# A change to a kernel

A Trainium2 kernel in Tile for eight cores. Each change is traced through the code before it is run; then its result is given, and at the end why.

## The inputs

From the reference program:

~~~python
D_MODEL = 1024
BATCH = 1
SEQ = 256
DEPTH = 2
N_MIXERS = 2
N_CONV_LAYERS = (DEPTH + 1) // 2
N_ATTN_LAYERS = DEPTH // 2
N_HEADS = 16
HEAD_DIM = D_MODEL // N_HEADS
MOBA_BLOCK = 256
MOBA_TOP_K = 3
Q_CHUNK = 64
CONV_WIDTH = 31
D_FF = 4 * D_MODEL
N_MOD = 6
EPS = 1e-6
kernel_name = "hybrid_conv_moba_adaln_trunk"
_drawn_inputs = setup_float32
def setup_float32(seed: int = 0) -> dict:
    key = jax.random.key(0)
    ks = iter(jax.random.split(key, 32))
    nrm = lambda shape, s: jax.random.normal(next(ks), shape, jnp.float32) * s
    D = D_MODEL
    return {
        "x": nrm((BATCH, SEQ, D), 1.0),
        "c": nrm((BATCH, D), 1.0),
        "ada_w": nrm((DEPTH, D, N_MOD * D), 0.5 * D ** -0.5),
        "ada_b": nrm((DEPTH, N_MOD * D), 0.02),
        "mix_norm_g": 1.0 + nrm((DEPTH, D), 0.1),
        "mlp_norm_g": 1.0 + nrm((DEPTH, D), 0.1),
        "conv_w_in": nrm((N_CONV_LAYERS, D, 2 * D), D ** -0.5),
        "conv_b_in": nrm((N_CONV_LAYERS, 2 * D), 0.02),
        "conv_dw": nrm((N_CONV_LAYERS, CONV_WIDTH, D), CONV_WIDTH ** -0.5),
        "conv_dw_b": nrm((N_CONV_LAYERS, D), 0.02),
        "conv_ln_g": 1.0 + nrm((N_CONV_LAYERS, D), 0.1),
        "conv_ln_b": nrm((N_CONV_LAYERS, D), 0.02),
        "conv_w_out": nrm((N_CONV_LAYERS, D, D), D ** -0.5),
        "conv_b_out": nrm((N_CONV_LAYERS, D), 0.02),
        "attn_w_qkv": nrm((N_ATTN_LAYERS, D, 3 * D), D ** -0.5),
        "attn_q_norm_g": 1.0 + nrm((N_ATTN_LAYERS, HEAD_DIM), 0.1),
        "attn_k_norm_g": 1.0 + nrm((N_ATTN_LAYERS, HEAD_DIM), 0.1),
        "attn_w_o": nrm((N_ATTN_LAYERS, D, D), D ** -0.5),
        "mlp_w1": nrm((DEPTH, D, D_FF), D ** -0.5),
        "mlp_w2": nrm((DEPTH, D_FF, D), D_FF ** -0.5),
    }
def setup_float32(seed=0):
    import zlib
    import numpy as np
    out = dict(_drawn_inputs(seed))
    spreads = {}
    factors = {'conv_b_in': 8.0,
     'conv_dw_b': 7.632,
     'conv_ln_b': 8.0,
     'conv_b_out': 8.0,
     'attn_q_norm_g': 8.0,
     'attn_k_norm_g': 6.435}
    for name, (base, spread) in spreads.items():
        noise = np.random.default_rng([zlib.crc32(name.encode()), seed]).standard_normal(out[name].shape)
        drawn = base * np.exp(spread * noise) if base else spread * noise
        out[name] = __import__('jax').numpy.asarray(drawn.astype(out[name].dtype))
    for name, factor in factors.items():
        out[name] = (out[name] * factor).astype(out[name].dtype)
    return out
def setup_inputs():
    return {k: jnp.asarray(v).astype(jnp.bfloat16) for k, v in setup_float32(0).items()}
~~~

## The kernel

This version passes the check below. Lines that stand in the diff are not repeated here, as marked.

~~~python
import numpy as np
import ml_dtypes
import concourse.bass as bass
from concourse import mybir
from concourse.masks import make_identity
BF = mybir.dt.bfloat16
F32 = mybir.dt.float32
ALL = ("core_a", "core_b", "hbm")
A = mybir.ActivationFunctionType
OP = mybir.AluOpType
AX = mybir.AxisListType
ET = mybir.EngineType
G8 = [list(range(8))]
EPS = 1e-6
def input_shard_spec():
    return {
        "c": (None, ALL),
        "ada_w": (None, ALL, None),
        "conv_dw": (None, None, ALL),
        "conv_dw_b": (None, ALL),
        "mlp_w1": (None, None, ALL),
        "mlp_w2": (None, ALL, None),
    }
def _alibi_rows():
    slopes = (2.0 ** (-8.0 * np.arange(1, 17) / 16)).astype(np.float32)
    full = slopes[:, None] * np.arange(256, dtype=np.float32)[None, :]
    parts, rest = [], full.copy()
    for _ in range(3):
        h = rest.astype(ml_dtypes.bfloat16)
        parts.append(h)
        rest = rest - h.astype(np.float32)
    rows = np.stack(parts, 0)
    return np.concatenate([rows[:, :, 0:128], rows], axis=2).reshape(3, 16 * 384)
def kernel(tc, ins, outs):
    nc = tc.nc
    P = 128
    with tc.sbuf_pool(name="sb", bufs=1) as sb, tc.psum_pool(name="psp", bufs=1) as psp:
        with tc.manual_schedule(engines={ET.SP, ET.PE, ET.DVE, ET.Activation, ET.Pool}):
            _emit(tc, nc, ins, outs, sb, psp, P)
def _emit(tc, nc, ins, outs, sb, psp, P):
    V, S, T, G = nc.vector, nc.scalar, nc.tensor, nc.gpsimd
    def tile(shape, dt, name, tag=None):
        return sb.tile(shape, dt, name=name, tag=tag or name)
    cnt = [0]
    def psum(shape, dt, tag):
        cnt[0] += 1
        return psp.tile(shape, dt, tag=tag, name=f"{tag}_{cnt[0]}")
    def exchange(pieces):
        with tc.collective(replica_groups=G8, shared_outs=[d for d, _, _, _ in pieces], sems=len(pieces)) as cc:
            incs = []
            for i, (d, s_, p, kind) in enumerate(pieces):
                incs.append(cc.remote_dma_broadcast_einops(d, s_, remote_sem=cc.sems[i], **{kind: p}))
            for i, (d, _, _, _) in enumerate(pieces):
                cc.wait_inc(cc.sems[i], incs[i], acquire=[d])
    def gate(loads, ev):
        for ld in loads:
# ... lines 57 to 87 stand in the diff
    G.dma_start(out=vb[8:16, :], in_=kp("conv_ln_b"))
    G.dma_start(out=vb[16:24, :], in_=kp("conv_b_out"))
    G.dma_start(out=vb[24:40, :], in_=kp("mlp_norm_g"))
    for i, nme in enumerate(("attn_q_norm_g", "attn_k_norm_g")):
        G.dma_start(out=vb[40 + i:41 + i, :].rearrange("o (h d) -> o h d", h=2), in_=ins[nme][:].unsqueeze(1).to_broadcast([1, 2, 64]))
    cmask = tile([P, P], BF, "cmask")
    G.memset(cmask[:], 0.0)
    G.affine_select(out=cmask[:], in_=cmask[:], compare_op=OP.is_ge, fill=-1e30, base=0,
                    pattern=[[-1, P]], channel_multiplier=1)
    plus8 = tile([P, 96], F32, "plus8")
    V.memset(plus8[:], 0.0)
    for c0 in (8, 32, 56, 80):
        V.memset(plus8[:, c0:c0 + 8], 0.125)
    ones = tile([P, 256], BF, "ones")
    V.memset(ones[:], 1.0)
    onesm = tile([P, P], BF, "onesm")
    V.memset(onesm[:], 1.0 / 1024)
    bones = tile([P, P], BF, "bones")
    V.memset(bones[:], 0.0)
    V.memset(bones[0:64, 0:64], 1.0 / 64)
    V.memset(bones[64:128, 64:128], 1.0 / 64)
    epst = tile([P, 1], F32, "epst")
    V.memset(epst[:], EPS)
    upad = tile([P, 286], BF, "upad")
    V.memset(upad[:, 0:30], 0.0)
    ones3 = tile([3, P], BF, "ones3")
    V.memset(ones3[:], 1.0)
    identf = tile([P, P], F32, "identf")
    V.tensor_copy(out=identf[:], in_=ident[:])
    pw = psum([P, 512], F32, "pW")
    def warm(n):
        for _ in range(n):
            T.matmul(pw[:, 0:256], lhsT=ident[:], rhs=ones[:], start=True, stop=True)
# ... lines 121 to 126 stand in the diff
    table(LNEXP)
    pva = psum([P, 1024], BF, "pA")
    T.transpose(pva[:, 0:112], va[:], ident[0:112, 0:112])
    vac = tile([P, 112], F32, "vac")
    V.tensor_copy(out=vac[:], in_=pva[:, 0:112])
    ab8 = tile([P, 96], F32, "ab8")
    V.scalar_tensor_tensor(out=ab8[:], in0=vac[:, 0:96], scalar=0.125, in1=plus8[:], op0=OP.mult, op1=OP.add)
    mixg = lambda l: vac[:, 96 + l * 8:104 + l * 8]
    pvd = psum([P, 1024], BF, "pB")
    T.transpose(pvd[:, 0:32], vd[:], ident[0:32, 0:32])
    dwc = tile([P, 32], BF, "dwc")
# ... lines 138 to 169 stand in the diff
    kb = tile([3, 768], BF, "kb")
    alibi_d = nc.inline_tensor(_alibi_rows(), name="alibi_rows")
    nc.sync.dma_start(out=kb[:], in_=alibi_d[:, bass.ds(pid * 768, 768)])
# ... lines 173 to 180 stand in the diff
            T.transpose(ptx[k // 4][:, k % 4, t * P:(t + 1) * P], xt[:, t, k * P:(k + 1) * P], ident[:])
    sq = tile([P, 3, 1024], BF, "sqx")
    ssx = tile([P, 3], F32, "ssx")
    rsx = tile([P, 2], F32, "rsx")
    S.activation(out=sq[:, 0, :], in_=xt[:, 0, :], func=A.Square, accum_out=ssx[:, 0:1])
    V.scalar_tensor_tensor(out=sq[:, 1, 0:512], in0=xt[:, 1, 512:1024], scalar=1.0, in1=xt[:, 1, 512:1024], op0=OP.mult, op1=OP.mult, accum_out=ssx[:, 2:3])
    S.activation(out=sq[:, 2, 0:512], in_=xt[:, 1, 0:512], func=A.Square, accum_out=ssx[:, 1:2])
    mods_sum("a")
    amul0 = tile([P, 8], F32, "amul0")
    V.tensor_tensor(out=amul0[:], in0=mod(0, 1), in1=mixg(0), op=OP.mult)
    shb0 = tile([P, 8], BF, "shb0")
    V.tensor_copy(out=shb0[:], in_=mod(0, 0))
    h0 = tile([P, 8, 256], BF, "h0")
    def evac0(k, eng):
        pt = ptx[k // 4][:, k % 4, :]
        if eng is V:
            V.tensor_scalar(out=h0[:, k, :], in0=pt, scalar1=amul0[:, k:k + 1], scalar2=None, op0=OP.mult)
        else:
            S.activation(out=h0[:, k, :], in_=pt, func=A.Copy, scale=amul0[:, k:k + 1])
# ... lines 200 to 210 stand in the diff
    for h in (1, 0):
        if h == 0:
            pg = psum([P, 512], F32, "pF")
            for k in range(8):
                T.matmul(pg[:, 0:256], lhsT=wci[:, k, 1, :], rhs=h0[:, k, :], start=k == 0, stop=k == 7)
            prs = psum([P, 512], F32, "pC")
            for t in range(2):
                T.matmul(prs[:, t * P:(t + 1) * P], lhsT=rsx[:, t:t + 1].to_broadcast([P, P]), rhs=identf[:], start=True, stop=True)
        for k in range(8):
            T.matmul(pcs[:, h:h + 1], lhsT=wci[:, k, h, :], rhs=shb0[:, k:k + 1], start=k == 0, stop=k == 7)
    bi = tile([P, 2], F32, "bi")
    V.tensor_copy(out=bi[:], in_=pvi[:, 0:2])
    cin = tile([P, 2], F32, "cin")
    V.tensor_tensor(out=cin[:, 1:2], in0=pcs[:, 1:2], in1=bi[:, 1:2], op=OP.add)
    rsb0 = tile([P, 256], F32, "rsb0")
    S.copy(out=rsb0[:], in_=prs[:, 0:256])
    pa = psum([P, 512], F32, "pG")
    for k in range(8):
        T.matmul(pa[:, 0:256], lhsT=wci[:, k, 0, :], rhs=h0[:, k, :], start=k == 0, stop=k == 7)
    gs = tile([P, 256], F32, "gs")
    V.tensor_tensor(out=gs[:], in0=pg[:, 0:256], in1=rsb0[:], op=OP.mult)
    sg = tile([P, 256], F32, "sg")
# ... lines 233 to 253 stand in the diff
    V.tensor_copy(out=vbc[:], in_=pvb[:, 0:42])
    lng, lnb, bout = vbc[:, 0:8], vbc[:, 8:16], vbc[:, 16:24]
    mlpg = lambda l: vbc[:, 24 + l * 8:32 + l * 8]
    pxo = psum([P, 8, 32], BF, "pB")
    for k in range(8):
        T.transpose(pxo[:, k, :], xo[:, k * P:(k + 1) * P], ident[0:32, 0:32])
    xres = tile([P, 8, 32], F32, "xres")
# ... lines 261 to 280 stand in the diff
    V.tensor_tensor(out=var[:], in0=psq[:, 0:32], in1=msq[:], op=OP.subtract)
    V.tensor_scalar(out=var[:], in0=var[:], scalar1=0.0, scalar2=None, op0=OP.max)
# ... lines 283 to 290 stand in the diff
    V.tensor_tensor(out=z[:], in0=z[:], in1=cb(lnb), op=OP.add)
    vv = tile([P, 8, 32], BF, "vv")
    S.activation(out=vv[:], in_=z[:], func=A.Silu)
    table(LNEXP)
    def proj_norm(w, rhs, xb, g1, amul, nm, exch):
        g1A = tile([P, 8], F32, "g1A" + nm)
        V.tensor_tensor(out=g1A[:], in0=g1, in1=amul, op=OP.mult)
        xbA = tile([P, 8, 32], F32, "xbA" + nm)
        V.tensor_tensor(out=xbA[:], in0=xb[:], in1=cb(amul), op=OP.mult)
        py = [psum([P, 4, 32], F32, t) for t in ("pG", "pF")]
        xr = tile([P, 8, 32], F32, "x" + nm)
        xa = tile([P, 8, 32], BF, "xa" + nm)
        tmp = tile([P, 8, 32], F32, "tm" + nm)
        for i in range(2):
            for m in range(4 * i, 4 * i + 4):
                for k in range(8):
                    T.matmul(py[i][:, m % 4, :], lhsT=w[:, k, m * P:(m + 1) * P], rhs=rhs[:, k, :], start=k == 0, stop=k == 7)
        for i in range(2):
            s = slice(4 * i, 4 * i + 4)
            V.tensor_tensor(out=tmp[:, s, :], in0=py[i][:], in1=cb(g1A[:, s], 4), op=OP.mult)
            ev = V.tensor_tensor(out=xa[:, s, :], in0=tmp[:, s, :], in1=xbA[:, s, :], op=OP.add)
        for i in range(2):
# ... lines 313 to 319 stand in the diff
        for i in range(2):
            S.activation(out=s2[:, 4 * i:4 * i + 4, :], in_=xr[:, 4 * i:4 * i + 4, :], func=A.Square)
        ps = psum([P, 512], F32, "pE")
# ... lines 323 to 335 stand in the diff
        pr_ = psum([P, 512], F32, tag)
        for m in range(n):
            for k in range(8):
                T.matmul(pr_[:, m:m + 1], lhsT=w(k, m), rhs=shb[:, k:k + 1], start=k == 0, stop=k == 7)
        col = tile([P, n], F32, "col" + nm)
        V.tensor_copy(out=col[:], in_=pr_[:, 0:n])
        return col
    PIECES = ((0, 4), (4, 6), (6, 8))
    def mlp(l, hg, rsb, col, nm, before_out, during):
        hid = tile([P, 4, 256], BF, "hid" + nm)
        pms = [psum([P, 2, 256], F32, t) for t in ("pA", "pB")]
        for kh in range(2):
            for m in range(4):
# ... lines 349 to 360 stand in the diff
        po = [psum([P, 2, 256], F32, t) for t in ("pC", "pD", "pE", "pF")]
        slot = lambda m: po[m % 4][:, m // 4, :]
        def evac(m):
            i = [i for i, (a, b) in enumerate(PIECES) if a <= m < b][0]
            src = slot(m).rearrange("p (s t) -> p s t", s=8)
            dst = hp[i][:, :, m - PIECES[i][0], :]
            if m == 7:
                V.tensor_scalar(out=dst[:, 0:4, :], in0=src[:, 0:4, :], scalar1=g2[:, m:m + 1], scalar2=None, op0=OP.mult)
                return S.activation(out=dst[:, 4:8, :], in_=src[:, 4:8, :], func=A.Copy, scale=g2[:, m:m + 1])
            if m % 2 == 0:
                return S.activation(out=dst, in_=src, func=A.Copy, scale=g2[:, m:m + 1])
            return V.tensor_scalar(out=dst, in0=src, scalar1=g2[:, m:m + 1], scalar2=None, op0=OP.mult)
        for k in range(4):
            for m in range(4):
                T.matmul(slot(m), lhsT=w2[l][:, k, m * P:(m + 1) * P], rhs=hid[:, k, :], start=k == 0, stop=k == 3)
        for m in range(4):
            evac(m)
        for m in range(4, 8):
            for k in range(4):
# ... lines 380 to 391 stand in the diff
    V.tensor_tensor(out=amul1[:], in0=mod(0, 4), in1=mlpg(0), op=OP.mult)
    gb = tile([P, 8], F32, "gb")
    V.tensor_tensor(out=gb[:], in0=mod(0, 2), in1=bout, op=OP.mult)
    xb = tile([P, 8, 32], F32, "xb")
    V.tensor_tensor(out=xb[:], in0=xres[:], in1=cb(gb[:]), op=OP.add)
    cols = {}
    def during1():
        cols[1] = shift_cols(mod(0, 3), lambda k, m: w1[0][:, k, m * P:(m + 1) * P], 4, "1", "pC")
        warm(6)
    x1, hg1, rsb1, ev = proj_norm(wout, vv, xb, mod(0, 2), amul1[:], "1", during1)
    wqkv = tile([P, 8, 3, P], BF, "wqkv")
    def load_qkv(h):
        return nc.sync.dma_start(out=wqkv[:, :, h, :], in_=ins["attn_w_qkv"][0, :, bass.ds(pid * 128 + h * 1024, 128)].rearrange("(k p) n -> p k n", p=P))
# ... lines 405 to 510 stand in the diff
    def during4():
        cols[3] = shift_cols(mod(1, 3), lambda k, m: w1[1][:, k, m * P:(m + 1) * P], 4, "3", "pC")
        warm(6)
# ... lines 514 to 530 stand in the diff
~~~

## The check

Each version is built for the chip and then run in the instruction-level simulator with its race detector on. The run must end, and the outputs must be finite and agree with the reference within bounds. A version can fail by a data race, a semaphore race, a deadlock, NaN or inf, wrong values, a read of memory that it has not written, or a refusal by the build. The simulator fills memory that was never written with NaN and refuses most reads of bytes that still belong to an earlier tile. Tile gives a tile its slot at its first write; tiles of one tag take their slots in the order in which the code first writes them, while other ready work may be reordered; a deadlock over slots is found when the kernel is built. The race detector takes semaphore waits and drains, with what follows from them, as order. Queue order serves between TensorE's matmuls and transposes, except in the row-tile case below; on another engine it does not order a compute instruction's write after an earlier compute instruction's read, whatever the distance. It also counts as data races, when nothing orders them, two engines on one PSUM bank and 32-partition quadrant, reads included; two matmuls from different row tiles of one tiling mode into one bank and quadrant; and two Pool instructions in which different Q7 cores both read or both write the same 16 partitions, the cores being counted from each operand's start partition. A wait on an engine's compute instruction covers its earlier compute instructions. Most reads of SBUF or PSUM bytes last written under another tensor's name are refused, padding included.

## Change 1, to the kernel above

~~~diff
--- before.py
+++ after.py
@@ -57,31 +57,31 @@
             tc.add_manual_dep(ld.ins, ev.ins.name, mybir.DependencyInfo(mybir.DependencyClass.Sync, mybir.DependencyReason.DATA), reason="pace loads")
     table = S.preload_act_table_set
     SILU, LNEXP, SIGM = "silu_and_others", "natural_log_exp_and_others", "sigmoid_and_others"
-    ct = tile([P, 1], BF, "ct")
-    nc.sync.dma_start(out=ct[:], in_=ins["c"][0].rearrange("(p o) -> p o", o=1))
     adaw = tile([P, 2, 6144], BF, "adaw")
     def load_ada(l, j0, j1):
         return nc.sync.dma_start(out=adaw[:, l, j0 * P:j1 * P], in_=ins["ada_w"][l, :, j0 * P:j1 * P])
     load_ada(0, 0, 16)
+    ct = tile([P, 1], BF, "ct")
+    S.dma_start(out=ct[:], in_=ins["c"][0].rearrange("(p o) -> p o", o=1))
     va = tile([112, P], BF, "va")
-    S.dma_start(out=va[0:96, :], in_=ins["ada_b"][:].rearrange("l (k p) -> (l k) p", p=P))
-    S.dma_start(out=va[96:112, :], in_=ins["mix_norm_g"][:].rearrange("l (k p) -> (l k) p", p=P))
+    nc.sync.dma_start(out=va[0:96, :], in_=ins["ada_b"][:].rearrange("l (k p) -> (l k) p", p=P))
     vd = tile([32, P], BF, "vd")
     S.dma_start(out=vd[0:31, :], in_=ins["conv_dw"][0])
+    S.dma_start(out=vd[31:32, :], in_=ins["conv_dw_b"][:])
+    S.dma_start(out=va[96:112, :], in_=ins["mix_norm_g"][:].rearrange("l (k p) -> (l k) p", p=P))
     xt = tile([P, 2, 1024], BF, "xt")
     for t in range(2):
         nc.sync.dma_start(out=xt[:, t, :], in_=ins["x"][0, t * P:(t + 1) * P, :])
     pid = nc.sync.partition_id()
-    vi = tile([2, P], BF, "vi")
-    nc.sync.dma_start(out=vi[:], in_=ins["conv_b_in"][0].rearrange("(h c) -> h c", h=2)[:, bass.ds(pid * 128, 128)])
     wci = tile([P, 8, 2, P], BF, "wci")
     def load_ci(q, h):
         src = ins["conv_w_in"][0].rearrange("(k p) (h n) -> p k h n", p=P, h=2)
         return nc.sync.dma_start(out=wci[:, 4 * q:4 * q + 4, h, :], in_=src[:, 4 * q:4 * q + 4, h, bass.ds(pid * 128, 128)])
     load_ci(0, 1)
+    vi = tile([2, P], BF, "vi")
+    nc.sync.dma_start(out=vi[:], in_=ins["conv_b_in"][0].rearrange("(h c) -> h c", h=2)[:, bass.ds(pid * 128, 128)])
     ident = tile([P, P], BF, "ident")
     make_identity(nc, ident[:])
-    G.dma_start(out=vd[31:32, :], in_=ins["conv_dw_b"][:])
     vb = tile([48, P], BF, "vb")
     kp = lambda nme: ins[nme][:].rearrange("l (k p) -> (l k) p", p=P)
     G.dma_start(out=vb[0:8, :], in_=kp("conv_ln_g"))
@@ -121,6 +121,7 @@
     def rsqrt(out, in_):
         S.activation(out=out, in_=in_, func=A.Ln, bias=epst[0:in_.shape[0], :])
         return S.activation(out=out, in_=out, func=A.Exp, scale=-0.5)
+    warm(12)
     table(SILU)
     cond = tile([P, 1], BF, "cond")
     S.activation(out=cond[:], in_=ct[:], func=A.Silu)
@@ -138,32 +139,34 @@
     V.tensor_copy(out=dwc[:], in_=pvd[:, 0:32])
     dwb = tile([P, 1], F32, "dwb")
     V.tensor_copy(out=dwb[:], in_=pvd[:, 31:32])
-    dg = tile([P, 31, P], BF, "dg")
+    dg = tile([P, 20, P], BF, "dg")
+    dg2 = tile([P, 11, P], BF, "dg2")
     def diag(j0, j1):
         V.tensor_tensor(out=dg[:, j0:j1, :], in0=ident[:].unsqueeze(1).to_broadcast([P, j1 - j0, P]),
                         in1=dwc[:, j0:j1].unsqueeze(2).to_broadcast([P, j1 - j0, P]), op=OP.mult)
     mods = tile([P, 96], F32, "mods")
     mod = lambda l, j: mods[:, l * 48 + j * 8:l * 48 + j * 8 + 8]
     mparts = {}
-    def gemv(name, l, j0, j1, tag):
-        n = j1 - j0
+    def gemv(name, cols, tag):
+        c0, c1 = cols
+        n = c1 - c0
         pm = psum([P, 512], F32, tag)
-        for j in range(n):
-            T.matmul(pm[:, j:j + 1], lhsT=adaw[:, l, (j0 + j) * P:(j0 + j + 1) * P], rhs=cond[:], start=True, stop=True)
-        c0 = l * 48 + j0
+        for i, c in enumerate(range(c0, c1)):
+            l, j = c // 48, c % 48
+            T.matmul(pm[:, i:i + 1], lhsT=adaw[:, l, j * P:(j + 1) * P], rhs=cond[:], start=True, stop=True)
         part = tile([P, n], F32, "mp" + name)
-        ev = V.tensor_tensor(out=part[:], in0=pm[:, 0:n], in1=ab8[:, c0:c0 + n], op=OP.add)
+        ev = V.tensor_tensor(out=part[:], in0=pm[:, 0:n], in1=ab8[:, c0:c1], op=OP.add)
         allp = tile([P, 8, n], F32, "ma" + name)
-        mparts[name] = (part, allp, c0, n)
-        exchange([(allp[:], part[:], "R p f -> S p R f", "repeat")])
-        return ev
+        mparts[name] = (allp, c0, n)
+        return (allp[:], part[:], "R p f -> S p R f", "repeat"), ev
     def mods_sum(name):
-        _, allp, c0, n = mparts[name]
+        allp, c0, n = mparts[name]
         V.tensor_reduce(out=mods[:, c0:c0 + n], in_=allp[:].rearrange("p r f -> p f r"), axis=AX.X, op=OP.add)
-    diag(0, 4)
-    ev = gemv("a", 0, 0, 16, "pC")
-    loads = [load_ci(1, 1), load_ci(0, 0), load_ci(1, 0)]
-    gate(loads[:1], ev)
+    diag(0, 2)
+    piece, ev = gemv("a", (0, 16), "pC")
+    exchange([piece])
+    lds = [load_ci(1, 1), load_ci(0, 0), load_ci(1, 0)]
+    gate(lds[:1], ev)
     load_ada(0, 16, 40)
     xo = tile([32, 1024], BF, "xo")
     nc.sync.dma_start(out=xo[:], in_=ins["x"][0, bass.ds(pid * 32, 32), :])
@@ -173,8 +176,10 @@
     wout = tile([P, 8, 1024], BF, "wout", "wo")
     def load_k(dst, src, q, n):
         return nc.sync.dma_start(out=dst[:, q * n:(q + 1) * n, :], in_=src.rearrange("(k p) n -> p k n", p=P)[:, q * n:(q + 1) * n, :])
-    for q in range(2):
-        load_k(wout, ins["conv_w_out"][0], q, 2)
+    for q in range(5):
+        load_k(wout, ins["conv_w_out"][0], q, 1)
+    G.tensor_tensor(out=dg2[:], in0=ident[:].unsqueeze(1).to_broadcast([P, 11, P]),
+                    in1=dwc[:, 20:31].unsqueeze(2).to_broadcast([P, 11, P]), op=OP.mult)
     ptx = [psum([P, 4, 256], BF, "pD"), psum([P, 4, 256], BF, "pE")]
     for t in range(2):
         for k in range(8):
@@ -200,11 +205,14 @@
     evac0(0, V)
     V.tensor_tensor(out=ssx[:, 1:2], in0=ssx[:, 1:2], in1=ssx[:, 2:3], op=OP.add)
     rl_ = tile([P, 2], F32, "rlx")
+    evac0(1, S)
+    evac0(3, S)
     S.activation(out=rl_[:], in_=ssx[:, 0:2], func=A.Ln, bias=epst[:], scale=1.0 / 1024)
     S.activation(out=rsx[:], in_=rl_[:], func=A.Exp, scale=-0.5)
     table(SIGM)
-    for k, e in ((1, V), (2, V), (3, V), (4, V), (5, S), (6, V), (7, S)):
-        evac0(k, e)
+    for k in (2, 4, 5, 6, 7):
+        evac0(k, V)
+    diag(2, 11)
     pvi = psum([P, 1024], BF, "pA")
     T.transpose(pvi[:, 0:2], vi[:], ident[0:2, 0:2])
     pcs = psum([P, 512], F32, "pB")
@@ -233,21 +241,27 @@
     S.activation(out=sg[:], in_=gs[:], func=A.Sigmoid, bias=cin[:, 1:2])
     table(LNEXP)
     V.tensor_tensor(out=cin[:, 0:1], in0=pcs[:, 0:1], in1=bi[:, 0:1], op=OP.add)
-    diag(4, 16)
     as_ = tile([P, 256], F32, "as_")
     V.tensor_tensor(out=as_[:], in0=pa[:, 0:256], in1=rsb0[:], op=OP.mult)
     V.scalar_tensor_tensor(out=upad[:, 30:286], in0=as_[:], scalar=cin[:, 0:1], in1=sg[:], op0=OP.add, op1=OP.mult)
-    diag(16, 31)
-    pc = psum([P, 512], F32, "pD")
-    for j in range(31):
-        T.matmul(pc[:, 0:256], lhsT=dg[:, j, :], rhs=upad[:, j:j + 256], start=j == 0, stop=j == 30)
+    diag(11, 20)
     u2 = tile([P, 256], BF, "u2")
     ut = tile([P, 8, 32], BF, "ut")
-    V.tensor_scalar(out=u2[:, 0:128], in0=pc[:, 0:128], scalar1=dwb[:], scalar2=None, op0=OP.add)
-    ev = S.activation(out=u2[:, 128:256], in_=pc[:, 128:256], func=A.Identity, bias=dwb[:])
-    exchange([(ut[:], u2[:].rearrange("p (s t) -> p s t", s=8), "R p S t -> S p R t", "rearrange")])
-    loads = [load_k(wout, ins["conv_w_out"][0], q, 2) for q in range(2, 4)]
-    gate(loads[:1], ev)
+    for hf in range(2):
+        t0 = 128 * hf
+        pc = psum([P, 512], F32, ("pD", "pE")[hf])
+        for j in range(31):
+            w = dg[:, j, :] if j < 20 else dg2[:, j - 20, :]
+            T.matmul(pc[:, 0:128], lhsT=w, rhs=upad[:, t0 + j:t0 + j + 128], start=j == 0, stop=j == 30)
+        if hf == 0:
+            V.tensor_scalar(out=u2[:, 0:128], in0=pc[:, 0:128], scalar1=dwb[:], scalar2=None, op0=OP.add)
+        else:
+            evu = S.activation(out=u2[:, 128:256], in_=pc[:, 0:128], func=A.Identity, bias=dwb[:])
+    piece, ev = gemv("b", (16, 40), "pC")
+    exchange([(ut[:], u2[:].rearrange("p (s t) -> p s t", s=8), "R p S t -> S p R t", "rearrange"), piece])
+    gate([load_k(wout, ins["conv_w_out"][0], 5, 1)], evu)
+    lds = [load_k(wout, ins["conv_w_out"][0], q, 1) for q in (6, 7)]
+    gate(lds[:1], ev)
     pvb = psum([P, 1024], BF, "pA")
     T.transpose(pvb[:, 0:42], vb[0:42, :], ident[0:42, 0:42])
     vbc = tile([P, 42], F32, "vbc")
@@ -261,20 +275,21 @@
     V.tensor_copy(out=xres[:], in_=pxo[:])
     qkg = tile([P, 1], F32, "qkg")
     V.scalar_tensor_tensor(out=qkg[:], in0=vbc[:, 40:41], scalar=0.125, in1=vbc[:, 41:42], op0=OP.mult, op1=OP.mult)
-    gemv("b", 0, 16, 40, "pC")
-    w1 = [tile([P, 8, 512], BF, f"w1_{l}", "w1") for l in range(2)]
-    w2 = [tile([P, 4, 1024], BF, f"w2_{l}", "w2") for l in range(2)]
+    w1 = [tile([P, 8, 512], BF, "w1_0", "w1")]
+    w2 = [tile([P, 4, 1024], BF, "w2_0", "w2")]
     [load_k(w1[0], ins["mlp_w1"][0], q, 4) for q in range(2)]
     bc = lambda ap, n=8: ap.unsqueeze(1).to_broadcast([P, n, 32])
     cb = lambda ap, n=8: ap.unsqueeze(2).to_broadcast([P, n, 32])
     usq = tile([P, 8, 32], BF, "usq")
     V.tensor_tensor(out=usq[:], in0=ut[:], in1=ut[:], op=OP.mult)
-    pmean = psum([P, 512], F32, "pE")
+    d = tile([P, 8, 32], F32, "d")
+    pmean = psum([P, 512], F32, "pG")
     for k in range(8):
         T.matmul(pmean[:, 0:32], lhsT=onesm[:], rhs=ut[:, k, :], start=k == 0, stop=k == 7)
     psq = psum([P, 512], F32, "pF")
     for k in range(8):
         T.matmul(psq[:, 0:32], lhsT=onesm[:], rhs=usq[:, k, :], start=k == 0, stop=k == 7)
+    V.tensor_tensor(out=d[:], in0=ut[:], in1=bc(pmean[:, 0:32]), op=OP.subtract)
     msq = tile([P, 32], F32, "msq")
     S.activation(out=msq[:], in_=pmean[:, 0:32], func=A.Square)
     var = tile([P, 32], F32, "var")
@@ -283,8 +298,6 @@
     rln = tile([P, 32], F32, "rln")
     rsqrt(rln[:], var[:])
     table(SILU)
-    d = tile([P, 8, 32], F32, "d")
-    V.tensor_tensor(out=d[:], in0=ut[:], in1=bc(pmean[:, 0:32]), op=OP.subtract)
     V.tensor_tensor(out=d[:], in0=d[:], in1=cb(lng), op=OP.mult)
     z = tile([P, 8, 32], F32, "z")
     V.tensor_tensor(out=z[:], in0=d[:], in1=bc(rln[:]), op=OP.mult)
@@ -313,7 +326,7 @@
             s = slice(4 * i, 4 * i + 4)
             V.tensor_tensor(out=xr[:, s, :], in0=py[i][:], in1=cb(g1[:, s], 4), op=OP.mult)
             V.tensor_tensor(out=xr[:, s, :], in0=xr[:, s, :], in1=xb[:, s, :], op=OP.add)
-        hg, rsb = stats_send(xr, xa, nm, exch)
+        hg, rsb, ev = stats_send(xr, xa, nm, exch)
         return xr, hg, rsb, ev
     def stats_send(xr, xa, nm, during):
         s2 = tile([P, 8, 32], BF, "s2" + nm)
@@ -323,13 +336,13 @@
         for k in range(8):
             T.matmul(ps[:, 0:32], lhsT=onesm[:], rhs=s2[:, k, :], start=k == 0, stop=k == 7)
         rr = tile([P, 32], F32, "rr" + nm)
-        rsqrt(rr[:], ps[:, 0:32])
+        ev = rsqrt(rr[:], ps[:, 0:32])
         hg = [tile([P, 4, 256], BF, f"hg{nm}{i}") for i in range(2)]
         rsb = tile([P, 256], F32, "rsb" + nm)
         exchange([(hg[i][:].rearrange("p k (r t) -> p k r t", r=8), xa[:, 4 * i:4 * i + 4, :], "R p k t -> S p k R t", "repeat") for i in range(2)]
                  + [(rsb[:].rearrange("p (r t) -> p r t", r=8), rr[:], "R p t -> S p R t", "repeat")])
         during()
-        return hg, rsb
+        return hg, rsb, ev
     def shift_cols(sh, w, n, nm, tag):
         shb = tile([P, 8], BF, "shb" + nm)
         V.tensor_copy(out=shb[:], in_=sh)
@@ -349,12 +362,19 @@
                 for k in range(4):
                     T.matmul(pms[m // 2][:, m % 2, :], lhsT=w1[l][:, kh * 4 + k, m * P:(m + 1) * P], rhs=hg[kh][:, k, :],
                              start=kh == 0 and k == 0 and m % 2 == 0, stop=kh == 1 and k == 3 and m % 2 == 1)
+        tt = [tile([P, 256], F32, f"tt{nm}{m}") for m in range(4)]
+        rl = [tile([P, 256], BF, f"rl{nm}{m}") for m in range(4)]
+        def sqr(m):
+            V.tensor_tensor(out=hid[:, m, :], in0=rl[m][:], in1=rl[m][:], op=OP.mult)
         for m in range(4):
-            tt = tile([P, 256], F32, f"tt{nm}{m}")
-            V.tensor_tensor(out=tt[:], in0=pms[m // 2][:, m % 2, :], in1=rsb[:], op=OP.mult)
-            rl = tile([P, 256], BF, f"rl{nm}{m}")
-            S.activation(out=rl[:], in_=tt[:], func=A.Relu, bias=col[:, m:m + 1])
-            V.tensor_tensor(out=hid[:, m, :], in0=rl[:], in1=rl[:], op=OP.mult)
+            V.tensor_tensor(out=tt[m][:], in0=pms[m // 2][:, m % 2, :], in1=rsb[:], op=OP.mult)
+            if m < 3:
+                S.activation(out=rl[m][:], in_=tt[m][:], func=A.Relu, bias=col[:, m:m + 1])
+            else:
+                V.tensor_scalar(out=rl[m][:], in0=tt[m][:], scalar1=col[:, m:m + 1], scalar2=0.0, op0=OP.add, op1=OP.max)
+            if m > 0:
+                sqr(m - 1)
+        sqr(3)
         before_out()
         g2 = mod(l, 5)
         hp = [tile([P, 8, b - a, 32], BF, f"hp{nm}{i}") for i, (a, b) in enumerate(PIECES)]
@@ -380,12 +400,12 @@
                 T.matmul(slot(m), lhsT=w2[l][:, k, m * P:(m + 1) * P], rhs=hid[:, k, :], start=k == 0, stop=k == 3)
             ev = evac(m)
         rp = [tile([P, 8, 32 * (b - a)], BF, f"rp{nm}{i}") for i, (a, b) in enumerate(PIECES)]
-        exchange([(rp[i][:], hp[i][:].rearrange("p s m t -> p s (m t)"), "R p S f -> S p R f", "rearrange") for i in range(3)])
-        during()
-        pr = psum([P, 8, 32], F32, "pG")
+        extra = during()
+        exchange([(rp[i][:], hp[i][:].rearrange("p s m t -> p s (m t)"), "R p S f -> S p R f", "rearrange") for i in range(3)] + extra)
+        pr = [psum([P, 4, 32], F32, t) for t in ("pG", "pA")]
         for i, (a, b) in enumerate(PIECES):
             for r in range(8):
-                T.matmul(pr[:, a:b, :].rearrange("p m t -> p (m t)"), lhsT=ident[:], rhs=rp[i][:, r, :], start=r == 0, stop=r == 7)
+                T.matmul(pr[a // 4][:, a % 4:a % 4 + b - a, :].rearrange("p m t -> p (m t)"), lhsT=ident[:], rhs=rp[i][:, r, :], start=r == 0, stop=r == 7)
         return pr, ev
     mods_sum("b")
     amul1 = tile([P, 8], F32, "amul1")
@@ -405,106 +425,121 @@
     lds = [load_k(w2[0], ins["mlp_w2"][0], 0, 2), load_ada(0, 40, 48), load_k(w2[0], ins["mlp_w2"][0], 1, 2), load_ada(1, 0, 16), load_qkv(0)]
     gate(lds[:1], ev)
     def before1():
-        gemv("e", 0, 40, 48, "pG")
+        piece, _ = gemv("e", (40, 48), "pG")
+        exchange([piece])
         mods_sum("e")
     def during2():
-        gemv("c", 1, 0, 16, "pA")
-        warm(4)
+        piece, _ = gemv("c", (48, 64), "pB")
+        warm(3)
+        return [piece]
     pr, ev = mlp(0, hg1, rsb1, cols[1], "1", before1, during2)
+    mods_sum("c")
+    amul2 = tile([P, 8], F32, "amul2")
+    V.tensor_tensor(out=amul2[:], in0=mod(1, 1), in1=mixg(1), op=OP.mult)
     x2 = tile([P, 8, 32], F32, "x2")
     xa2 = tile([P, 8, 32], BF, "xa2")
-    V.tensor_tensor(out=xa2[:], in0=pr[:], in1=x1[:], op=OP.add)
-    ev2 = V.tensor_tensor(out=x2[:], in0=pr[:], in1=x1[:], op=OP.add)
+    for i in range(2):
+        s_ = slice(4 * i, 4 * i + 4)
+        V.tensor_tensor(out=x2[:, s_, :], in0=pr[i][:], in1=x1[:, s_, :], op=OP.add)
+        V.tensor_tensor(out=xa2[:, s_, :], in0=x2[:, s_, :], in1=cb(amul2[:, s_], 4), op=OP.mult)
     lds = [load_qkv(1), load_qkv(2)]
     gate(lds[:1], ev)
-    wqs = tile([P, 8, 3, P], BF, "wqs")
     psc = []
     def during3():
-        mods_sum("c")
-        amul2 = tile([P, 8], F32, "amul2")
-        V.tensor_tensor(out=amul2[:], in0=mod(1, 1), in1=mixg(1), op=OP.mult)
-        for h in range(3):
-            if h == 2:
-                cols["q"] = shift_cols(mod(1, 0), lambda k, m: wqkv[:, k, m, :], 3, "2", "pD")
-            for k in range(8):
-                V.tensor_scalar(out=wqs[:, k, h, :], in0=wqkv[:, k, h, :], scalar1=amul2[:, k:k + 1], scalar2=None, op0=OP.mult)
         psc.extend([psum([P, 512], F32, "pF"), psum([P, 512], F32, "pG")])
         for i in range(2):
-            T.matmul(psc[i][:, 0:384], lhsT=ones3[:], rhs=kb[:, i * 384:(i + 1) * 384], start=True, stop=False)
-            for c0, nk in ((0, 128), (128, 256)):
-                T.matmul(psc[i][:, c0 + nk - 128:c0 + nk], lhsT=ident[:], rhs=cmask[:], start=False, stop=False)
-    hg2, rsb2 = stats_send(x2, xa2, "2", during3)
+            T.matmul(psc[i][:, 0:256], lhsT=ones3[:], rhs=kb[:, i * 384 + 128:(i + 1) * 384], start=True, stop=False)
+            T.matmul(psc[i][:, 128:256], lhsT=ident[:], rhs=cmask[:], start=False, stop=False)
+        warm(6)
+        cols["q"] = shift_cols(mod(1, 0), lambda k, m: wqkv[:, k, m, :], 3, "2", "pD")
+    hg2, rsb2, ev2 = stats_send(x2, xa2, "2", during3)
     wo = tile([P, 8, 1024], BF, "wo", "wo")
-    lds = [load_ada(1, 16, 48)] + [load_k(wo, ins["attn_w_o"][0], q, 2) for q in range(4)]
+    lds = [load_ada(1, 16, 48)] + [load_k(wo, ins["attn_w_o"][0], q, 2) for q in range(2)]
     gate(lds[:1], ev2)
     colq = cols["q"]
-    cqg = tile([P, 1], F32, "cqg")
     pqk = [psum([P, 512], F32, t) for t in ("pA", "pB", "pC")]
-    for h in range(3):
-        for kh in range(2):
-            for k in range(4):
-                T.matmul(pqk[h][:, 0:256], lhsT=wqs[:, kh * 4 + k, h, :], rhs=hg2[kh][:, k, :], start=kh == 0 and k == 0, stop=kh == 1 and k == 3)
+    def qkv_mm(h, kh):
+        for k in range(4):
+            T.matmul(pqk[h][:, 0:256], lhsT=wqkv[:, kh * 4 + k, h, :], rhs=hg2[kh][:, k, :], start=kh == 0 and k == 0, stop=kh == 1 and k == 3)
     tq = [tile([P, 256], F32, f"tq{h}") for h in range(3)]
+    sqk = [tile([P, 256], BF, f"sqk{h}") for h in range(2)]
     qk = [tile([P, 256], BF, f"qk{h}") for h in range(2)]
     rqk = [tile([P, 256], F32, f"rqk{h}") for h in range(2)]
     tqg = tile([P, 256], F32, "tqg")
+    pss = [psum([P, 512], F32, t) for t in ("pD", "pE")]
     for h in range(2):
+        for kh in range(2):
+            qkv_mm(h, kh)
         V.tensor_tensor(out=tq[h][:], in0=pqk[h][:, 0:256], in1=rsb2[:], op=OP.mult)
-        sqk = tile([P, 256], BF, f"sqk{h}")
-        S.activation(out=sqk[:], in_=tq[h][:], func=A.Square, bias=colq[:, h:h + 1])
-        pss = psum([P, 512], F32, ("pD", "pE")[h])
-        T.matmul(pss[:, 0:256], lhsT=bones[:], rhs=sqk[:], start=True, stop=True)
-        rsqrt(rqk[h][:], pss[:, 0:256])
+        S.activation(out=sqk[h][:], in_=tq[h][:], func=A.Square, bias=colq[:, h:h + 1])
+    qkv_mm(2, 0)
+    T.matmul(pss[0][:, 0:256], lhsT=bones[:], rhs=sqk[0][:], start=True, stop=True)
+    T.matmul(pss[1][:, 0:256], lhsT=bones[:], rhs=sqk[1][:], start=True, stop=True)
+    qkv_mm(2, 1)
+    piece, evd = gemv("d", (64, 96), "pA")
+    exchange([piece])
+    lds = [load_k(wo, ins["attn_w_o"][0], q, 2) for q in range(2, 4)]
+    gate(lds[:1], evd)
+    for h in range(2):
+        rsqrt(rqk[h][:], pss[h][:, 0:256])
     V.tensor_scalar(out=tqg[:], in0=tq[0][:], scalar1=colq[:, 0:1], scalar2=qkg[:], op0=OP.add, op1=OP.mult)
+    V.tensor_tensor(out=qk[0][:], in0=tqg[:], in1=rqk[0][:], op=OP.mult)
     V.tensor_tensor(out=tq[2][:], in0=pqk[2][:, 0:256], in1=rsb2[:], op=OP.mult)
-    V.tensor_tensor(out=qk[0][:], in0=tqg[:], in1=rqk[0][:], op=OP.mult)
     V.scalar_tensor_tensor(out=qk[1][:], in0=tq[1][:], scalar=colq[:, 1:2], in1=rqk[1][:], op0=OP.add, op1=OP.mult)
     vch = tile([P, 256], BF, "vch")
     S.activation(out=vch[:], in_=tq[2][:], func=A.Identity, bias=colq[:, 2:3])
-    for i in range(2):
-        b = slice(64 * i, 64 * i + 64)
-        for c0, nk in ((128, 256), (0, 128)):
-            T.matmul(psc[i][:, c0:c0 + nk], lhsT=qk[0][b, c0:c0 + 128], rhs=qk[1][b, 0:nk], start=False, stop=c0 == 0)
-    pvt = psum([P, 1024], BF, "pA")
+    pss0 = [psum([P, P], F32, t) for t in ("pA", "pB")]
+    for i in range(2):
+        T.matmul(pss0[i][:], lhsT=ones3[:], rhs=kb[:, i * 384:i * 384 + 128], start=True, stop=False)
+        T.matmul(pss0[i][:], lhsT=ident[:], rhs=cmask[:], start=False, stop=False)
+    hd = lambda i: slice(64 * i, 64 * i + 64)
+    for i in range(2):
+        T.matmul(psc[i][:, 0:256], lhsT=qk[0][hd(i), 128:256], rhs=qk[1][hd(i), :], start=False, stop=True)
+    for i in range(2):
+        T.matmul(pss0[i][:], lhsT=qk[0][hd(i), 0:128], rhs=qk[1][hd(i), 0:128], start=False, stop=True)
+    pvt = psum([P, 1024], BF, "pC")
     for t in range(2):
         T.transpose(pvt[:, t * P:(t + 1) * P], vch[:, t * P:(t + 1) * P], ident[:])
     vt = tile([P, 256], BF, "vt")
-    nmx = tile([P, 4], F32, "nmx")
-    sm = tile([P, 4], F32, "sm")
-    rsm = tile([P, 4], F32, "rsm")
-    pb = tile([P, 2, 384], BF, "pb")
-    pbn = tile([P, 2, 384], BF, "pbn")
-    ptt = tile([P, 2, 384], BF, "ptt")
-    work = [(0, 128, 384), (1, 128, 384), (0, 0, 128), (1, 0, 128)]
-    for j, (i, c0, c1) in enumerate(work):
-        V.tensor_reduce(out=nmx[:, j:j + 1], in_=psc[i][:, c0:c1], axis=AX.X, op=OP.max, negate=True)
-        S.activation(out=pb[:, i, c0:c1], in_=psc[i][:, c0:c1], func=A.Exp, bias=nmx[:, j:j + 1], accum_out=sm[:, j:j + 1])
+    nmx = [tile([P, 1], F32, f"nmx{j}") for j in range(4)]
+    sm = [tile([P, 1], F32, f"sm{j}") for j in range(4)]
+    rsm = [tile([P, 1], F32, f"rsm{j}") for j in range(4)]
+    work = [(0, 256), (1, 256), (0, 128), (1, 128)]
+    pb = [tile([P, n], BF, f"pb{j}") for j, (_, n) in enumerate(work)]
+    pbn = [tile([P, n], BF, f"pbn{j}") for j, (_, n) in enumerate(work)]
+    ptt = [tile([P, n], BF, f"ptt{j}") for j, (_, n) in enumerate(work)]
+    scores = [psc[0][:, 0:256], psc[1][:, 0:256], pss0[0][:], pss0[1][:]]
+    for j in range(4):
+        V.tensor_reduce(out=nmx[j][:], in_=scores[j], axis=AX.X, op=OP.max, negate=True)
+    for j in range(4):
+        S.activation(out=pb[j][:], in_=scores[j], func=A.Exp, bias=nmx[j][:], accum_out=sm[j][:])
     S.copy(out=vt[:], in_=pvt[:, 0:256])
-    pt = [psum([P, 1024], BF, t) for t in ("pD", "pE")]
-    for j, (i, c0, c1) in enumerate(work):
-        V.reciprocal(out=rsm[:, j:j + 1], in_=sm[:, j:j + 1])
-        V.tensor_scalar(out=pbn[:, i, c0:c1], in0=pb[:, i, c0:c1], scalar1=rsm[:, j:j + 1], scalar2=None, op0=OP.mult)
-        for b0 in range(c0, c1, P):
-            T.transpose(pt[i][:, b0:b0 + P], pbn[:, i, b0:b0 + P], ident[:])
-    po = psum([P, 512], F32, "pB")
-    for j, (i, c0, c1) in enumerate(work):
-        (S.copy if i == 0 else V.tensor_copy)(out=ptt[:, i, c0:c1], in_=pt[i][:, c0:c1])
-    for j, (i, c0, c1) in enumerate(work):
-        b = slice(64 * i, 64 * i + 64)
-        vs = lambda t: vt[:, t * 128 + 64 * i:t * 128 + 64 * i + 64]
-        if c0 == 128:
-            T.matmul(po[b, 128:256], lhsT=vs(0), rhs=ptt[:, i, 128:256], start=True, stop=False)
-            T.matmul(po[b, 128:256], lhsT=vs(1), rhs=ptt[:, i, 256:384], start=False, stop=True)
-        else:
-            T.matmul(po[b, 0:128], lhsT=vs(0), rhs=ptt[:, i, 0:128], start=True, stop=True)
+    pt = [psum([P, 1024], BF, t) for t in ("pD", "pE", "pF", "pG")]
+    for j, (i, n) in enumerate(work):
+        V.reciprocal(out=rsm[j][:], in_=sm[j][:])
+        V.tensor_scalar(out=pbn[j][:], in0=pb[j][:], scalar1=rsm[j][:], scalar2=None, op0=OP.mult)
+        for b0 in range(0, n, P):
+            T.transpose(pt[j][:, b0:b0 + P], pbn[j][:, b0:b0 + P], ident[:])
+    S.copy(out=ptt[0][:], in_=pt[0][:, 0:256])
+    S.copy(out=ptt[1][:], in_=pt[1][:, 0:256])
+    V.tensor_copy(out=ptt[2][:], in_=pt[2][:, 0:128])
+    V.tensor_copy(out=ptt[3][:], in_=pt[3][:, 0:128])
+    vs = lambda t, i: vt[:, t * 128 + 64 * i:t * 128 + 64 * i + 64]
+    po = [psum([P, 512], F32, t) for t in ("pA", "pB")]
+    for i in range(2):
+        T.matmul(po[0][hd(i), 0:128], lhsT=vs(0, i), rhs=ptt[i][:, 0:128], start=True, stop=False)
+        T.matmul(po[0][hd(i), 0:128], lhsT=vs(1, i), rhs=ptt[i][:, 128:256], start=False, stop=True)
+    for i in range(2):
+        T.matmul(po[1][hd(i), 0:128], lhsT=vs(0, i), rhs=ptt[2 + i][:], start=True, stop=True)
     ob = tile([P, 256], BF, "ob")
-    V.tensor_copy(out=ob[:, 128:256], in_=po[:, 128:256])
-    ev = S.copy(out=ob[:, 0:128], in_=po[:, 0:128])
+    S.copy(out=ob[:, 128:256], in_=po[0][:, 0:128])
+    ev = V.tensor_copy(out=ob[:, 0:128], in_=po[1][:, 0:128])
     ot = tile([P, 8, 32], BF, "ot")
     exchange([(ot[:], ob[:].rearrange("p (s t) -> p s t", s=8), "R p S t -> S p R t", "rearrange")])
+    w1.append(tile([P, 8, 512], BF, "w1_1", "w1"))
+    w2.append(tile([P, 4, 1024], BF, "w2_1", "w2"))
     lds = [load_k(w1[1], ins["mlp_w1"][1], q, 4) for q in range(2)]
     gate(lds[:1], ev)
-    gemv("d", 1, 16, 48, "pA")
     mods_sum("d")
     amul3 = tile([P, 8], F32, "amul3")
     V.tensor_tensor(out=amul3[:], in0=mod(1, 4), in1=mlpg(1), op=OP.mult)
@@ -514,17 +549,22 @@
     x3, hg3, rsb3, ev = proj_norm(wo, ot, x2, mod(1, 2), amul3[:], "3", during4)
     lds = [load_k(w2[1], ins["mlp_w2"][1], q, 2) for q in range(2)]
     gate(lds[:1], ev)
-    pr, ev = mlp(1, hg3, rsb3, cols[3], "3", lambda: None, lambda: warm(4))
+    def during5():
+        warm(3)
+        return []
+    pr, ev = mlp(1, hg3, rsb3, cols[3], "3", lambda: None, during5)
     x4 = tile([P, 8, 32], BF, "x4")
-    V.tensor_tensor(out=x4[:], in0=pr[:], in1=x3[:], op=OP.add)
-    pf = psum([P, 2, P], BF, "pA")
-    for k in range(8):
-        g, j = k // 2, k % 2
-        T.transpose(pf[32 * g:32 * g + 32, j, :], x4[:, k, :], ident[:], tile_position=(0, 32 * g))
-    fo = tile([P, 256], BF, "fo")
-    V.tensor_copy(out=fo[:], in_=pf[:].rearrange("p j c -> p (j c)"))
-    fin = tile([P, 8, 256], BF, "fin")
-    exchange([(fin[:], fo[:], "R p f -> S p R f", "repeat")])
+    fo = tile([P, 2, P], BF, "fo")
+    fin = [tile([P, 8, 256], BF, f"fin{i}") for i in range(2)]
     ov = outs[0][0].rearrange("(r t) (g f) -> g t r f", t=32, g=4)
+    for i in range(2):
+        s_ = slice(4 * i, 4 * i + 4)
+        V.tensor_tensor(out=x4[:, s_, :], in0=pr[i][:], in1=x3[:, s_, :], op=OP.add)
+        pf = psum([P, 2, P], BF, ("pB", "pC")[i])
+        for k in range(4 * i, 4 * i + 4):
+            g, j = k // 2, k % 2
+            T.transpose(pf[32 * g:32 * g + 32, j, :], x4[:, k, :], ident[:], tile_position=(0, 32 * g))
+        V.tensor_copy(out=fo[64 * i:64 * i + 64], in_=pf[64 * i:64 * i + 64])
+    exchange([(fin[i][64 * i:64 * i + 64], fo[64 * i:64 * i + 64].rearrange("p j c -> p (j c)"), "R p f -> S p R f", "repeat") for i in range(2)])
     for g in range(4):
-        (nc.sync if g % 2 == 0 else nc.scalar).dma_start(out=ov[g], in_=fin[32 * g:32 * g + 32])
+        (nc.sync if g % 2 == 0 else nc.scalar).dma_start(out=ov[g], in_=fin[g // 2][32 * g:32 * g + 32])
~~~

### Trace

1. Hunks in order.
- Loads: `ct`, `vd`, part of `va` move to the ACT queue; `vi` moves later.
- `warm(12)` is added on pW.
- `dg` shrinks to 20 and `dg2` (11) is built on Pool. `gemv` takes global columns and returns a piece; `exchange` is called outside.
- `wout` loads in eight pieces. The `evac0` split changes. The conv runs in two halves on pD and pE. Pieces `ut` and "b" share one exchange.
- `pmean` goes to pG and `d` moves up. `w1`/`w2` second tiles are made late. `ev` now comes from `rsqrt`.
- The mlp's relu loop is pipelined; `during` precedes the exchange; `pr` takes pG and pA.
- Attention: `wqs` goes away and `amul2` scales `xa2`; scores split into `psc` (pF, pG) and `pss0` (pA, pB); `pt` takes pD–pG, `po` pA and pB, `pvt` pC.
- Output: `pf` on pB and pC, two `fin` tiles.

2. Are all rows of the loaded tiles still written? `va[0:96]` comes from SP and `va[96:112]` from ACT; the transpose reads `va`, 112 rows. `vd[0:31]` and `vd[31:32]` are both on ACT, and 32 rows are transposed. `conv_dw_b` has 1024/8 = 128 values per core, which fits `[1,128]`. `ct` is written before the Silu. `warm(12)` reads `ident` and `ones`, both written above it; nothing printed reads pW.

3. Do the diagonals cover 31 taps? `diag(0,2)`, `diag(2,11)`, `diag(11,20)` fill 0..19; `dg2` takes `dwc[:, 20:31]`, 11 columns. The read is `dg2[:, j - 20, :]`: j=20 gives 0, j=30 gives 10. `dg2` is on Pool with SBUF operands, and the Trainium skill's GPSIMD page denies that engine PSUM. All operands start at partition 0, so each Q7 core keeps its own 16 partitions, as it does for `ident`. Bytes are unchanged: 5120 + 2816 = 7936 per partition.

4. `gemv` by hand. "a": (0,16), l=0, j 0..15. "b": c=16..39, l=0. "e": 40..47. "c": c=48 gives l=1, j=0, last j=15. "d": c=64 gives j=16, c=95 gives j=47. The loads `load_ada(0,0,16)`, `(0,16,40)`, `(0,40,48)`, `(1,0,16)`, `(1,16,48)` each stand earlier on SP than the corresponding gemv. The piece has four fields, as `exchange` unpacks. Each `mods_sum` follows the exchange of its piece: "b" with `ut`, "c" as `extra`, "d" in the attention part.

5. `evac0`: V takes 0, 2, 4, 5, 6, 7 and S takes 1, 3; all eight `h0` slices exist. V and S both read bank pD, for instance k=0 and k=1. Is that a collision? Both are accesses of the one tensor `ptx[0]`, and Tile serializes two engines on a bank within a tensor, so a semaphore orders them. `Copy` needs no table switch, because the Trainium skill's ScalarE page puts copy in every set.

6. Conv halves. hf=0, j=0 reads `upad[:, 0:128]`; hf=1, j=0 reads 128:256; hf=1, j=30 reads 158:286, the exact end. Columns 0:30 come from the memset, 30:286 from the V op. `pc` reuses pD and pE after the `evac0` reads of `ptx`. V drains pD and S drains pE, so the halves use separate banks. `wout`: q 0..4, then 5, then 6 and 7, eight slices with n=1. Gates on `evu` and `ev` name instructions already emitted, whose inputs loaded on SP were issued there earlier, so SP closes no cycle.

7. `pmean` on pG follows `pa`, last read by `as_`. V's `d` and S's `msq` both read the tensor `pmean`; the same-bank rule orders them. `d` is written before its multiply by `lng`. pG next goes to `py[0]`, after these reads in program order.

8. The mlp. m=0: tt, S relu. m=1: tt, relu, `sqr(0)`. m=3: V add and max, `sqr(2)`, then `sqr(3)`. All four `hid` slices are written. The m=3 form, a column scalar and 0.0, equals Relu with bias. `during2` uses pB, whose `pms[1]` reads ended with tt at m=3. `pr`: piece (0,4) maps to `pr[0][:,0:4]`, (4,6) to `pr[1][:,0:2]`, (6,8) to `pr[1][:,2:4]`. Does the start of the third piece spoil the second, both in bank pA? The PSUM page says first_mm clears bits, not data; the second group has already issued its r=7, and matmuls complete in program order. It is sound. Slots pG ("e", or `py[0]` in layer 1) and pA (`pms[0]`) were read out earlier.

9. The scaling moved from weights to activations: `xa2 = x2 * amul2`, sent as `hg2`; statistics still come from unscaled `x2`. The product with raw `wqkv`, times `rsb2`, is the same function, and the shift column already used raw `wqkv`. `load_qkv(0..2)` all precede `shift_cols` on SP. Their gates use mlp evacuations that do not need them.

10. Attention banks. `pqk` pA, pB, pC; `pss` pD after `shift_cols`' copy, pE after `ps` is read by `rsqrt`. "d" takes pA after tq[0] is formed. `pss0` then takes pA after that gemv's V add and pB after tq[1]. `pvt` takes pC after tq[2]'s read, which V issues earlier. `pt[2]`, `pt[3]` take pF, pG after the reduce and exp of `psc`; `po` takes pA, pB after the exps of `pss0`. PE meets no slot whose releasing reader sits behind PE's own later work. Chain: exps need scores, scores need qk, qk needs `pss`; all earlier.

11. Could row tiles collide in `pss0[1]`? Its writers are `ones3` (K=3, row 0), `ident` (K=128) and `qk` rows 64:128 (K=64). The check names different row tiles of one tiling mode; 3 rows, 128 rows and 64 rows are three different sizes of tile, and only the 64-row one sits at row 64. No second 64-row tile writes that bank in this group; `qk` rows 0:64 go to `pss0[0]`, another bank. The exact mode classification is not printed, which leaves a small residue.

12. Values. `kb` per head is 128 columns for query block 0, then 256. `psc` takes 128:384, the mask lands on 128:256, and queries are 128:256. `pss0` takes 0:128 with the mask and queries 0:128. In `work`, j=0,1 have 256 keys and j=2,3 have 128. `po[0]` sums both key blocks into `ob[:,128:256]`; `po[1]` fills `ob[:,0:128]`. The starts of heads 0 and 1 cover quadrants 0–1 and 2–3, so neither clears the other.

13. Late tiles: `w1.append` precedes the load of `w1[1]`, and `w2[1]` likewise. Their slot waits on layer 0's mlp, already issued.

14. Output. i=0: k 0..3, g 0,1, partitions 0:64; i=1: g 2,3, partitions 64:128. Each copy reads only the half of `pf` that was transposed. `fin[0]` receives 0:64 and is read by g=0,1; `fin[1]` receives 64:128 and is read by g=2,3. Unwritten halves stay unread. `fin` adds 4096 bytes per partition and `wqs` frees 6144, so space does not grow from these.

15. Weighing: no fault was established. The riskiest new access is the `pss0[1]` sequence on bank pB, closed by `lhsT=qk[0][hd(i), 0:128]` with a bank per head. The implementation of `tc.collective` is unseen. The forecast is a pass.

Verdict before the run: it passes the check (chance of passing: 84 in 100).

### Result

The version passed the check.

## Why change 1 passed

A near version deadlocked:

~~~text
concourse.bass_interp.DeadlockException: Deadlock detected!
Tile pW_42_969 (needed by I-970, InstMatmult from kernel.py::156) is waiting for a slot of tag 'pW' of pool 'psp' (bufs=1); all of that tag's slots are held by pW_1_160.
If the tiles on a line above must be live at the same time, raise bufs= for their tag or give some of them another tag.
Core 0, ins I-971, InstMatmult from kernel.py::156 deadlocked waiting for instruction I-970, InstMatmult from kernel.py::156 to start in instruction I-971
Core 0, ins I-972, InstMatmult from kernel.py::156 deadlocked waiting for instruction I-971, InstMatmult from kernel.py::156 to start in instruction I-972
[cut]
~~~

From that version to this one (the hunks that bear on the fault; 3 others are left out):

~~~diff
--- before.py
+++ after.py
@@ -477,5 +477,5 @@
     T.matmul(pss[1][:, 0:256], lhsT=bones[:], rhs=sqk[1][:], start=True, stop=True)
     qkv_mm(2, 1)
-    piece, evd = gemv("d", (64, 96), "pW")
+    piece, evd = gemv("d", (64, 96), "pA")
     exchange([piece])
     lds = [load_k(wo, ins["attn_w_o"][0], q, 2) for q in range(2, 4)]
~~~

The easiest place to break was the choice of a PSUM tag for the moved gemv "d". The psum pool has `bufs=1`, so a new tile of a tag waits until every use of the earlier tile of that tag is done.

Tag pW never comes free before "d". Its one tile, `pw = psum([P, 512], F32, "pW")`, is written by each `warm(n)`, and calls still stand after "d": `warm(6)` in `during4` and `warm(3)` in `during5`. The near version wrote `gemv("d", (64, 96), "pW")`. Its matmul I-970 needed `pW_42_969`, the slot was held by `pW_1_160`, and that tile's later warm matmuls come behind "d" on the tensor queue. The message names the held slot, with I-971 and I-972 waiting behind I-970; that the later `warm` calls keep it held is read from the code.

This version writes `gemv("d", (64, 96), "pA")`. The earlier holder of pA there is `pqk[0]`. Its matmuls precede "d", and its only reader is the `V.tensor_tensor` forming `tq[0]`, which depends on nothing from "d". After `part` is formed on the vector engine, pA passes to `pss0[0]`.

The rule, slots given at first write in code order, comes from the stated check; the message shows only which tile waits and which one holds the slot. The near version gave no program, so nothing reached a chip.

The trace in hindsight. The forecast was right. Step 10 decided it: ""d" takes pA after tq[0] is formed" names the reader that frees the slot. No step asked what pW would have done; step 2 looked only for readers of pW.

Step 1 is false in "`ct`, `vd`, part of `va` move to the ACT queue": `va[0:96]` moves from ACT to SP, `va[96:112]` stays on ACT, and of `vd` only row 31 moves, from Pool. Step 9 is false in "Their gates use mlp evacuations": `gate(lds[:1], ev)` gates `load_qkv(1)` on the mlp's `ev`, while `load_qkv(0)` follows the `w2[0]` load gated on `proj_norm`'s `ev`.

Step 11 left the row-tile classification open; the pass settles it for the detector only. Step 15 names the unseen implementation of `tc.collective`.

To carry over. When a PSUM tile is moved to another tag in a pool with one buffer, list the tag's earlier tile and all its later uses, writes included. A tile reused for warm-up matmuls holds its slot until the last of them.
